# A change to a kernel

A Trainium2 kernel in raw Bass. Each change is traced through the code before it is run; then its result is given, and at the end why.

## The inputs

From the reference program:

~~~python
D_MODEL = 1024
BATCH = 1
SEQ = 1024
DEPTH = 1
CHUNK = 64
MIX_W = D_MODEL
MLSTM_HEADS = 4
MLSTM_DH = 3 * D_MODEL // 32
MLSTM_W = MLSTM_HEADS * MLSTM_DH
LRU_BLOCKS = 6
LRU_BW = D_MODEL // 16
LRU_W = LRU_BLOCKS * LRU_BW
LRU_CONV = 4
RG_C = 8.0
ATT_HEADS = 4
ATT_DH = D_MODEL // 16
ATT_W = ATT_HEADS * ATT_DH
IDX_HEADS = 4
IDX_DIM = 64
TOPK_MAX = 256
Q_BLOCK = CHUNK
D_FF = 11 * D_MODEL // 4
FFN_CONV = 3
EPS = 1e-6
IN_SPLITS = (MLSTM_W, MLSTM_W, MLSTM_W, MLSTM_W, MLSTM_HEADS, MLSTM_HEADS,
             LRU_W, LRU_W,
             ATT_W, ATT_W, ATT_W, IDX_HEADS * IDX_DIM, IDX_DIM, IDX_HEADS)
D_IN = sum(IN_SPLITS)
DEPTH_2 = 2
D_HEAD = 64
GRID_W = 64
Q_BLOCK_2 = 128
RMS_EPS = 1e-6
H_A = D_MODEL // (2 * D_HEAD)
WIN_R = 8
WIN_C = 16
H_B = D_MODEL // (2 * D_HEAD)
H_B_KV = H_B // 4
AXIAL_THETA = 10000.0
H_C = D_MODEL // (2 * D_HEAD)
Q_LORA = D_MODEL // 4
KV_LORA = D_MODEL // 8
C_NOPE = 64
C_ROPE = 32
C_V = 64
MLA_THETA = 10000.0
D_V = 2 * D_HEAD
def setup_inputs(seed=0):
    out = dict(first_inputs(seed))
    for name, value in second_inputs(seed + 1).items():
        if name != "x":
            out[name + "_2"] = value
    return out
def setup_inputs(seed=0):
    import zlib
    import numpy as np
    out = dict(_drawn_inputs(seed))
    spreads = {}
    factors = {'b_igate': 64.0,
     'lru_b_a': 8.0,
     'lru_b_x': 8.0,
     'ffn_conv_b': 6.252,
     'norm_e_2': 5.707,
     'gq_a_2': 8.0,
     'gk_a_2': 8.0,
     'rpb_a_2': 8.0,
     'gq_b_2': 8.0,
     'gk_b_2': 8.0,
     'g_cq_2': 8.0,
     'g_ckv_2': 8.0,
     'gq_c_2': 8.0,
     'gk_c_2': 8.0,
     'gq_d_2': 16.182,
     'gk_d_2': 13.519,
     'lam_q1_2': 64.0,
     'lam_k1_2': 64.0,
     'lam_q2_2': 4.682,
     'lam_k2_2': 64.0,
     'g_sub_d_2': 29.824}
    for name, (base, spread) in spreads.items():
        noise = np.random.default_rng([zlib.crc32(name.encode()), seed]).standard_normal(out[name].shape)
        drawn = base * np.exp(spread * noise) if base else spread * noise
        out[name] = __import__('jax').numpy.asarray(drawn.astype(out[name].dtype))
    for name, factor in factors.items():
        out[name] = (out[name] * factor).astype(out[name].dtype)
    return out
~~~

## The kernel

This version passes the check below. Parts that the changes do not touch are left out, as marked.

~~~python
from contextlib import ExitStack
import numpy as np
import concourse.bass as bass
from concourse import mybir
P = 128
S = 1024
D = 1024
KT = D // P
TT = S // P
# ... lines 10 to 15 stand in the diff
EPS = 1e-6
def shaped(a, shape):
    if len(shape) == 2:
        return a.rearrange("p (a b) -> p a b", b=shape[1])
    if len(shape) == 3:
        return a.rearrange("p (a b c) -> p a b c", b=shape[1], c=shape[2])
    if len(shape) == 4:
        return a.rearrange("p (a b c d) -> p a b c d", b=shape[1], c=shape[2], d=shape[3])
    return a
class Core:
    def __init__(self, nc, ctx, words, parts_words):
        self.nc, self.ctx = nc, ctx
        self.parts_words = parts_words
        self.arena = ctx.enter_context(nc.sbuf_tensor("arena", [P, words], F32))
        self.arena_at = nc.sbuf_base - 4 * words
        self.psum = ctx.enter_context(nc.psum_tensor("psum", [P, 8, HALF], F32))
        self.words, self.top = words, 0
        self.plain, self.parts_ctx = False, None
        self.open_parts("parts_mixer")
        self.free, self.used, self.total_cleared, self.arrivals = [], [], 0, 0
        self.pool_stored = [ctx.enter_context(nc.semaphore(f"pool_stored{s}")) for s in range(2)]
        self.pool_stored_count = [0, 0]
    def open_parts(self, name, dtype=None, split_words=0):
# ... lines 39 to 42 left out
        if split_words:
            self.splits = self.parts_ctx.enter_context(self.nc.sbuf_tensor(name + "_splits", [P, split_words], F32R))
        self.parts_size = self.parts_words - split_words
        self.parts = self.parts_ctx.enter_context(self.nc.sbuf_tensor(name, [P, self.parts_size], dtype or F32R))
        self.parts_at = (self.nc.sbuf_base - 4 * self.parts_words - self.arena_at) // 4
        self.parts_top = 0
    def placed(self, name, at, words, dtype):
        return self.nc.alloc_sbuf_tensor_at(name, [P, words], dtype, offset=self.arena_at + 4 * at)[:, :]
    def back_to(self, top):
        self.top = top
        if self.plain:
            self.parts_top = 0
    def take_parts(self, *shape):
# ... lines 56 to 59 left out
        return shaped(a, shape)
    def sem(self, name):
        if self.free:
            self.used.append(self.free.pop(0))
        else:
            self.used.append(self.ctx.enter_context(self.nc.semaphore(name)))
        return self.used[-1]
    def sems(self, name, n):
        return [self.sem(f"{name}{j}") for j in range(n)]
    def take(self, *shape):
        n = int(np.prod(shape))
        if self.plain and self.top + n > self.words:
            return self.take_parts(*shape)
        assert self.top + n <= self.words, (self.top, n)
        a = self.arena[:, self.top:self.top + n]
        self.top += n
        return shaped(a, shape)
class Region:
    def __init__(self, core, name, at, words):
        self.core, self.name, self.at, self.end, self.n = core, name, (at + 7) // 8 * 8, at + words, 0
    def take(self, *shape, dtype=F32):
        words = int(np.prod(shape))
        a = self.core.placed(f"{self.name}{self.n}", self.at, words, dtype)
        self.at, self.n = (self.at + words + 7) // 8 * 8, self.n + 1
        assert self.at <= self.end, (self.at, self.end)
        return shaped(a, shape)
# ... lines 86 to 96 left out
class Part(Stage):
    def __init__(self, done=(), sync=None, tensor=None, scalar=None, vector=None, gpsimd=None):
        self.done, self.methods = list(done), (sync, tensor, scalar, vector, gpsimd)
    def call(self, n, engine):
        if self.methods[n] is not None:
            self.methods[n](engine)
    def sync(self, sp):
        self.call(0, sp)
    def tensor(self, pe):
        self.call(1, pe)
    def scalar(self, act):
        self.call(2, act)
    def vector(self, dve):
        self.call(3, dve)
    def gpsimd(self, pool):
        self.call(4, pool)
class Handover(Stage):
    def __init__(self, core, arrived, opened, after):
        self.arrived, self.opened, self.after = arrived, opened, after
        self.cleared = core.used
        core.free, core.used = core.used + core.free, []
        core.total_cleared += len(self.cleared)
        self.open_at = core.total_cleared
        core.arrivals += 4
        self.arrive_at = core.arrivals
        core.arrivals += 4
        self.done = [(opened, self.open_at)]
# ... lines 124 to 132 left out
        for sem in self.cleared:
            pool.sem_clear(sem).then_inc(self.opened, 1)
        pool.wait_ge(self.opened, self.open_at)
class Retire(Stage):
    def __init__(self, core, arrived, opened, sems, after):
        self.arrived, self.opened, self.after, self.cleared = arrived, opened, after, list(sems)
        core.used = [sem for sem in core.used if all(sem is not gone for gone in self.cleared)]
        core.free = core.free + self.cleared
        core.total_cleared += len(self.cleared)
        self.open_at = core.total_cleared
        core.arrivals += 4
        self.arrive_at = core.arrivals
        self.done = [(opened, self.open_at)]
# ... lines 146 to 149 left out
    def clear(self, pool):
        hold(pool, self.after)
        pool.wait_ge(self.arrived, self.arrive_at)
        for sem in self.cleared:
            pool.sem_clear(sem).then_inc(self.opened, 1)
def hold(engine, conditions):
    for sem, value in conditions:
        engine.wait_ge(sem, value)
class NormTranspose(Stage):
    def __init__(self, core, name, x, gain, hT, after, parts_after, xs=None):
        self.in_place = xs is not None
        self.core, self.x, self.g, self.hT, self.after, self.parts_after = core, x, gain, hT, after, parts_after
# ... lines 162 to 234 left out
class SplitWeights(Stage):
    def __init__(self, core, name, w, blocks, width, users_per_block, after, parts_after):
        self.core, self.w, self.blocks, self.after, self.parts_after = core, w, blocks, after, parts_after
        self.users_per_block = users_per_block
        self.raw = core.take(2, KT * width)
        self.parts = core.take_parts(2, 2, KT, width)
        self.loaded = core.sems(f"{name}_w_loaded", 2)
        self.high_ready = core.sem(f"{name}_w_high_ready")
        self.low_ready = core.sems(f"{name}_w_low_ready", 2)
        self.used = core.sems(f"{name}_w_used", 2)
# ... lines 245 to 284 left out
class ProjectFeatures(Stage):
    def __init__(self, core, name, w, hT, out, blocks, after, w_after, parts_after):
        self.core, self.hT, self.out, self.after = core, hT, out, after
        self.blocks = blocks
        self.weights = SplitWeights(core, name, w, blocks, P, 2, w_after, parts_after)
        self.stage = core.take(2, S)
        self.act_out = core.sems(f"{name}_act_out", 2)
        self.stored = core.sems(f"{name}_stored", 2)
        self.done = [(self.stored[s], 1 + 16 * ((blocks + 1 - s) // 2)) for s in range(2)]
        self.multiplied = [(self.weights.used[s], 1 + 2 * ((blocks + 1 - s) // 2)) for s in range(2)]
# ... lines 295 to 324 left out
class ProjectTokens(Stage):
    def __init__(self, core, name, w, hT, out, blocks, width, after, w_after, parts_after, banks=(0, 1, 2, 3), stage_place=None):
        self.core, self.hT, self.after, self.banks = core, hT, after, banks
# ... lines 328 to 331 left out
        top = core.top
# ... lines 333 to 407 left out
class Attention(Stage):
    def __init__(self, core, name, steps, loads, stores, rounds, after, score_scale=1.0, zeros=(), aside=(None, None), splits=None):
        self.core, self.loads, self.stores, self.rounds, self.after = core, loads, stores, rounds, after
# ... lines 411 to 418 left out
        self.steps = [(s, st) for s in range(len(steps)) for st in steps[s]]
        self.N = len(self.steps)
# ... lines 421 to 455 left out
    def run(self, engine, order, aside=None):
        N = self.N
        def tiles(i, numbers, last=False):
            for n in numbers:
                def step(f, back, n=n):
# ... lines 461 to 532 left out
    def tensor(self, pe):
        N, ps = self.N, self.core.psum
# ... lines 535 to 538 left out
        def scores(i, n):
# ... lines 540 to 577 left out
    def scalar(self, act):
        N, ps = self.N, self.core.psum
# ... lines 580 to 582 left out
        def exps(i, n):
# ... lines 584 to 592 left out
            act.activation(self.p[:, n % 2, 0:keys], src, ACT.Exp, bias=self.nmax[:, n % 2:n % 2 + 1],
                           accum_out=self.total[:, n % 2:n % 2 + 1]).then_inc(self.expd, 1)
# ... lines 595 to 600 left out
    def vector(self, dve):
        N, ps = self.N, self.core.psum
# ... lines 603 to 606 left out
        def peak(i, n):
# ... lines 608 to 615 left out
            else:
                dve.sem_inc(self.peaks_begun, 1)
                dve.tensor_tensor_reduce(self.sb[:, n % 2, 0:keys], src, st["bias"], self.score_scale, -3.0e38, ALU.add, ALU.max, spot).then_inc(self.peaked, 1)
# ... lines 619 to 631 left out
        def finish(i, n):
            s, st = self.steps[n]
            if n == self.first_of[s]:
                dve.wait_ge(self.stage_free[s], i + 1)
            dve.wait_ge(self.attended, N * (i + 1) + n + 1)
            dve.wait_ge(self.inv_ready, N * i + n + 3)
            dv = st["v"][0].shape[-1]
            dve.tensor_scalar(st["out"], ps[:, 6 + n % 2, 0:dv], self.inv[:, n % 2:n % 2 + 1], None, ALU.mult).then_inc(self.finished, 1)
        self.run(dve, lambda step: (step(peak, 0), step(take_out, -1), step(finish, -2), step(inverse, -1)), self.vector_aside)
class WideAttention:
    BACK, GROUP = 6, 2
    def __init__(self, core, name, heads, dq, dv, q, k, v, out, loads_after, pe_after, act_after, own, raw, shared, kv_of_slot=False,
                 v_step=None, v_first=0, v_shared=False, aside=(None, None, None), out_sb=None):
        self.core, self.dq, self.dv = core, dq, dv
        self.loads_after, self.pe_after, self.act_after, self.ahead = loads_after, pe_after, act_after, None
        self.started = False
        self.rounds, self.N = heads // 2, 2 * TT
# ... lines 649 to 662 left out
        self.parted, self.begun = core.sems(f"{name}_parted", 2), s(f"{name}_begun")
# ... lines 664 to 701 left out
    def run(self, engine, order, aside=None):
        N, B = self.N, self.BACK
        def tiles(i, numbers, last=False):
            for n in numbers:
                def step(f, back, n=n):
# ... lines 707 to 738 left out
        rounds, N, G = self.rounds, self.N, self.G
# ... lines 740 to 759 left out
    def part(self, pool, i, s, n, whole, high, second, low, source):
        parted = self.parted[s]
        pool.sem_inc(self.begun, 1)
# ... lines 763 to 785 left out
    def tensor(self, pe):
        N, G, ps = self.N, self.G, self.core.psum
# ... lines 788 to 792 left out
        def scores(i, n):
# ... lines 794 to 850 left out
    def scalar(self, act):
        N, G, ps = self.N, self.G, self.core.psum
# ... lines 853 to 855 left out
        def exps(i, n):
# ... lines 857 to 860 left out
            act.activation(self.p[:, n % 2], src, ACT.Exp, bias=self.nmax[:, n % 2:n % 2 + 1],
                           accum_out=self.total[:, n % 4:n % 4 + 1]).then_inc(self.expd, 1)
# ... lines 863 to 868 left out
        def take(i, n):
            if n % 2:
                return
            act.wait_ge(self.attended, G * i + n // 2 + 3)
            act.wait_ge(self.backed, G * i + n // 2 + 1)
            act.activation(self.oT, ps[:, 6, 0:2 * P], ACT.Copy).then_inc(self.taken, 1)
# ... lines 875 to 879 left out
    def vector(self, dve):
        N, G, ps, dv = self.N, self.G, self.core.psum, self.dv
# ... lines 882 to 908 left out
        def finish(i, n):
# ... lines 910 to 925 left out
class Chain:
    def __init__(self, engine, sem, start=0):
        self.engine, self.sem, self.start, self.n = engine, sem, start, 0
    def __call__(self, instruction):
        instruction.then_inc(self.sem, 1)
        self.n += 1
        self.engine.wait_ge(self.sem, self.start + self.n)
def tokens(ap):
    return ap.rearrange("(t p) c -> p t c", p=P)
class Lru:
    F = 3
    def __init__(self, core, name, lx, lg, wa, wx, conv_w, conv_b, b_a, b_x, lam, out, places):
        F = self.F
        self.core, self.lx, self.lg, self.wa, self.wx, self.out = core, lx, lg, wa, wx, out
        self.conv_w, self.conv_b, self.b_a, self.b_x, self.lam = conv_w, conv_b, b_a, b_x, lam
        core.top = places[0]
        self.x = core.take(F, S)
        self.c = core.take(F, S)
        core.top = places[1]
# ... lines 945 to 948 left out
        core.top = places[2]
# ... lines 950 to 954 left out
        self.act_order, self.dve_order = s(f"{name}_act_order"), s(f"{name}_dve_order")
# ... lines 956 to 974 left out
    def clear(self, pool):
# ... lines 976 to 997 left out
        link = Chain(act, self.act_order)
        link(act.activation(self.t0, self.lam, ACT.Abs))
        link(act.activation(self.t0, self.t0, ACT.Exp, scale=-1.0))
# ... lines 1001 to 1020 left out
        link = Chain(dve, self.coef_order)
# ... lines 1022 to 1027 left out
        link = Chain(dve, self.conv_order)
# ... lines 1029 to 1042 left out
        link = Chain(dve, self.dve_order)
# ... lines 1044 to 1056 left out
class Mlstm:
    H, DH = 4, 96
    def __init__(self, core, name, q, k, gi, gf, v, mo, bi, bf, gain, scratch, out, rows_place):
        H, DH = self.H, self.DH
        self.core, self.q, self.k, self.gi, self.gf, self.v, self.mo = core, q, k, gi, gf, v, mo
        self.bi, self.bf, self.gain, self.scratch, self.out = bi, bf, gain, scratch, out
        self.em = core.take(H * TT)
        self.cs = core.take(H * TT)
        core.top = rows_place
# ... lines 1066 to 1069 left out
        self.act_order, self.dve_order = s(f"{name}_act_order"), s(f"{name}_dve_order")
# ... lines 1071 to 1076 left out
        self.scored, self.weighed, self.masked, self.multiplied = s(f"{name}_scored"), s(f"{name}_weighed"), s(f"{name}_masked"), s(f"{name}_multiplied")
# ... lines 1078 to 1082 left out
        self.N = 2 * TT
        self.loop_done = [(self.summed, 3 * self.N), (self.taken, 4 + 2 * self.N)]
    def place(self, core):
# ... lines 1086 to 1094 left out
        core.parts_top = base
# ... lines 1096 to 1098 left out
        core.parts_top = max(core.parts_top, base + 3 * 2 * S + 2 * TT * (DH + 1))
# ... lines 1100 to 1103 left out
    def store_row(self, sp):
        sp.wait_ge(self.gates_ready, 1)
        sp.dma_start(self.scratch, self.rows[5]).then_inc(self.rows_stored, 16)
        sp.wait_ge(self.rows_stored, 16)
    def load_heads(self, sp):
        DH, N = self.DH, self.N
        sp.wait_ge(self.ones_set, 1)
        with sp.Fori(0, 2) as i:
            for s in range(2):
# ... lines 1113 to 1117 left out
                row = self.scratch[bass.ds(h, 1), :]
                sp.dma_start(self.ab[:, s, :], row.rearrange("a t -> (a t)").partition_broadcast(P)).then_inc(self.loaded[s], 16)
# ... lines 1120 to 1129 left out
    def mask_diagonals(self, pool):
        pool.memset(self.vs[:, :, :, self.DH:self.DH + 1].rearrange("p a b c -> p (a b c)"), 1.0).then_inc(self.ones_set, 1)
        pool.sem_inc(self.masked, 2)
        with pool.Fori(0, 2) as i:
            for n in range(self.N):
# ... lines 1135 to 1137 left out
                pool.affine_select(out=w, in_=w, compare_op=ALU.is_ge, fill=0.0, base=0, pattern=[[1, P]],
                                   channel_multiplier=-1).then_inc(self.masked, 1)
# ... lines 1140 to 1143 left out
        for n, row in enumerate((self.rows[6], self.rows[7])):
# ... lines 1145 to 1149 left out
        N, ps, DH = self.N, self.core.psum, self.DH
# ... lines 1151 to 1171 left out
    def soften_forget_gates(self, act):
        link = Chain(act, self.act_order)
# ... lines 1174 to 1176 left out
        link(act.activation(t, t, ACT.Exp, scale=-1.0))
# ... lines 1178 to 1181 left out
    def weigh(self, act):
        N, ps, DH, H = self.N, self.core.psum, self.DH, self.H
# ... lines 1184 to 1211 left out
    def scan_gates(self, dve):
        link = Chain(dve, self.dve_order)
# ... lines 1214 to 1226 left out
    def take_columns(self, dve):
        ps, H = self.core.psum, self.H
        link = Chain(dve, self.columns_order)
        dve.wait_ge(self.columns_turned, 1)
# ... lines 1231 to 1237 stand in the diff
            for n in range(N):
                s, j = divmod(n, TT)
                if j == 0:
                    dve.wait_ge(self.summed, N * i + TT * (s + 1))
                dve.wait_ge(self.scored, N * i + n + 1)
                dve.wait_ge(self.masked, N * i + n + 3)
                w = S - j * P
                b = 2 * (n % 2)
# ... lines 1246 to 1254 stand in the diff
        link = Chain(dve, self.den_order)
        flat = "p h t e -> p (h t) e"
        dve.wait_ge(self.absolute, 1)
        link(dve.tensor_tensor(self.den, self.den, self.em, ALU.max))
# ... lines 1259 to 1261 left out
    def means(self, dve):
        link = Chain(dve, self.mean_order)
# ... lines 1264 to 1266 left out
    def normalize(self, dve):
        link = Chain(dve, self.end_order)
# ... lines 1269 to 1272 left out
    def gate(self, dve, h):
        DH = self.DH
        dve.wait_ge(self.og_ready, 1)
        g = self.gain[:, h * DH:(h + 1) * DH].unsqueeze(1).to_broadcast([P, TT, DH])
        dve.tensor_tensor(self.hn[:, h], self.hn[:, h], g, ALU.mult).then_inc(self.gained, 1)
# ... lines 1278 to 1284 stand in the diff
        H = self.H
        self.core, self.iq, self.ik, self.iw, self.scores, self.after = core, iq, ik, iw, scores, after
        self.qs = core.take(H, S)
        self.ks = core.take(S)
        self.wrow = core.take(S)[0:H]
        self.ws = core.take(TT, H)
        self.rel = core.take(2, S)
        s = core.sem
        self.zeroed, self.loaded = s(f"{name}_zeroed"), s(f"{name}_loaded")
        self.turned, self.weights_ready = s(f"{name}_turned"), s(f"{name}_weights_ready")
        self.scored, self.rectified, self.added = s(f"{name}_scored"), s(f"{name}_rectified"), s(f"{name}_added")
        self.cut = s(f"{name}_cut")
        self.padded = s(f"{name}_padded")
        self.done = [(self.cut, TT), (self.padded, 1)]
    def gpsimd(self, pool):
# ... lines 1300 to 1303 left out
        pool.memset(self.scores[0][:, P:2 * P], OUT_OF_REACH).then_inc(self.padded, 1)
# ... lines 1305 to 1339 left out
    def vector(self, dve):
# ... lines 1341 to 1344 left out
        for t in range(TT):
            keys = (t + 1) * P
            w = self.scores[t][:, 0:keys]
# ... lines 1348 to 1351 left out
                    dve.wait_ge(self.added, n)
                    dve.scalar_tensor_tensor(out=w, in0=self.rel[:, n % 2, 0:keys], scalar=self.ws[:, t, h:h + 1],
                                             in1=w, op0=ALU.mult, op1=ALU.add).then_inc(self.added, 1)
                else:
                    dve.tensor_scalar(w, self.rel[:, n % 2, 0:keys], self.ws[:, t, h:h + 1], None, ALU.mult).then_inc(self.added, 1)
# ... lines 1357 to 1394 stand in the diff
        self.x_after, self.gate_after = x_after if x_after is not None else after, gate_after if gate_after is not None else after
        self.core, self.sources, self.gate, self.catT, self.after = core, sources, gate, catT, after
        self.tiles = [(first + k) for src, first in sources for k in range(src.shape[1] // P)]
        self.cols = len(self.tiles) * P
        self.xs = core.take(TT, self.cols)
# ... lines 1400 to 1406 left out
        self.n = 2 * len(self.tiles)
# ... lines 1408 to 1416 left out
    def load_x(self, sp):
        hold(sp, self.x_after)
        for h in range(2):
            rows = slice(h * HALF, (h + 1) * HALF)
            at = 0
            for src, _ in self.sources:
# ... lines 1423 to 1430 left out
    def scalar(self, act):
# ... lines 1432 to 1436 left out
        for n in range(self.n) if self.split else range(0, self.n, 2):
            h, k = divmod(n, len(self.tiles))
            act.wait_ge(self.turned, n + 1)
            if self.split:
                act.activation(self.catT[:, 0, self.tiles[k], h * HALF:(h + 1) * HALF], self.core.psum[:, n % 8, :], ACT.Copy).then_inc(self.act_out, 1)
                continue
            act.activation(self.catT[:, self.tiles[k], h * HALF:(h + 1) * HALF], self.core.psum[:, n % 8, :], ACT.Copy).then_inc(self.act_out, 1)
    def vector(self, dve):
# ... lines 1445 to 1450 left out
        for n in range(self.n) if self.split else range(1, self.n, 2):
            h, k = divmod(n, len(self.tiles))
            if self.split:
                high, low = (self.catT[:, part, self.tiles[k], h * HALF:(h + 1) * HALF] for part in range(2))
# ... lines 1455 to 1458 left out
            dve.tensor_copy(self.catT[:, self.tiles[k], h * HALF:(h + 1) * HALF], self.core.psum[:, n % 8, :]).then_inc(self.dve_out, 1)
    def tensor(self, pe):
        hold(pe, self.after)
        for n in range(self.n):
            h, k = divmod(n, len(self.tiles))
# ... lines 1464 to 1475 left out
class OutProject(Stage):
    def __init__(self, core, name, actT, w, x, out, gain, after, loads=(), parts=None, w_after=None, ws=None, w_apart=False):
        self.core, self.actT, self.w, self.x, self.out, self.gain, self.after, self.loads = core, actT, w, x, out, gain, after, list(loads)
# ... lines 1479 to 1533 left out
    def scalar(self, act):
# ... lines 1535 to 1537 left out
        for t in range(TT):
# ... lines 1539 to 1543 left out
            act.activation(self.ys[:, t % 2], self.sum_of(t), ACT.Square, accum_out=spot).then_inc(self.squared, 1)
# ... lines 1545 to 1569 left out
class OutProjectSplit(Stage):
    BLOCKS, WIDTH = 4, 256
    def __init__(self, core, name, w, catT, x, out, xs, after, x_after, w_after, parts_after):
        self.core, self.catT, self.x, self.out, self.xs = core, catT, x, out, xs
        self.after, self.x_after = after, x_after
        self.weights = SplitWeights(core, name, w, self.BLOCKS, self.WIDTH, TT, w_after, parts_after)
        self.x_loaded = core.sems(f"{name}_x_loaded", 2)
        self.added = core.sem(f"{name}_added")
        self.stored = core.sem(f"{name}_stored")
        self.done = [(self.stored, 32)]
# ... lines 1580 to 1614 left out
class FfnUp(Stage):
    def __init__(self, core, name, w, hT, conv_w, conv_b, actT, after, w_after, parts_after):
        self.core, self.hT, self.conv_w, self.conv_b, self.actT, self.after = core, hT, conv_w, conv_b, actT, after
        self.tiles = actT.shape[2]
        self.early = None
        self.weights = SplitWeights(core, name, w, 2 * self.tiles, P, 1, w_after, parts_after)
        self.cs = core.take(2, S)
        s = core.sem
        self.tapped, self.lagged, self.conved, self.gelued, self.result = (
            s(f"{name}_{x}") for x in ("tapped", "lagged", "conved", "gelued", "result"))
        self.multiplied = [(self.weights.used[s], 1 + self.tiles) for s in range(2)]
        self.done = [(self.result, 1 + self.tiles)] + self.multiplied
# ... lines 1627 to 1689 left out
class FfnDown(Stage):
    RING, SPOT = 3, (0, 4)
    def __init__(self, core, name, up, w, x, out, post_gain, col_gain, hT, wring, aring, small):
        self.core, self.up, self.w, self.x, self.out, self.post_gain, self.col_gain, self.hT = core, up, w, x, out, post_gain, col_gain, hT
# ... lines 1694 to 1702 left out
        self.squared, self.rooted, self.inverted, self.drained = (s(f"{name}_{n}") for n in ("squared", "rooted", "inverted", "drained"))
# ... lines 1704 to 1708 left out
    def step(self, n):
# ... lines 1710 to 1717 left out
        at = self.SPOT[g] + 2 * j
# ... lines 1719 to 1721 left out
        at = self.SPOT[g] + 8 + 2 * j
# ... lines 1723 to 1840 left out
    def order(self, engine, split, drain, finish, part):
# ... lines 1842 to 1844 left out
        drain(engine, 0), drain(engine, 1), finish(engine, 0), drain(engine, 2)
# ... lines 1846 to 1851 left out
        drain(engine, 4), finish(engine, 4), drain(engine, 5)
# ... lines 1853 to 1860 left out
    def scalar(self, act):
        act.wait_ge(self.eps_set, 1)
        def drain(act, t):
            spot = self.ss[:, t:t + 1]
            act.wait_ge(self.summed, t + 1)
            act.activation(self.junk, self.sum_of(t), ACT.Square, accum_out=spot).then_inc(self.squared, 1)
            act.wait_ge(self.squared, t + 1)
            act.activation(spot, spot, ACT.Sqrt, scale=1.0 / D, bias=self.eps).then_inc(self.rooted, 1)
        def finish(act, t):
            spot = self.ss2[:, t:t + 1]
            act.wait_ge(self.added, t + 1)
            act.activation(self.junk, self.x_of(t), ACT.Square, accum_out=spot).then_inc(self.squared2, 1)
            act.wait_ge(self.squared2, t + 1)
            act.activation(spot, spot, ACT.Sqrt, scale=1.0 / D, bias=self.eps).then_inc(self.rooted2, 1)
            act.wait_ge(self.inverted2, t + 1)
            act.activation(self.y_of(t), self.x_of(t), ACT.Copy, scale=spot).then_inc(self.scaled, 1)
        def part(act, h, k):
            source, high, _ = self.parts_of(h, k)
            act.wait_ge(self.turned, 8 * h + k + 1)
            act.activation(high, source, ACT.Copy, scale=self.col_gain[:, k:k + 1]).then_inc(self.high_out, 1)
        self.order(act, self.high, drain, finish, part)
# ... lines 1882 to 1884 left out
    def vector(self, dve):
# ... lines 1886 to 1893 left out
        def finish(dve, t):
            spot = self.ss2[:, t:t + 1]
            dve.wait_ge(self.drained, t + 1)
            dve.wait_ge(self.x_loaded[t // 4], 16)
            dve.tensor_tensor(self.x_of(t), self.x_of(t), self.y_of(t), ALU.add).then_inc(self.added, 1)
            dve.wait_ge(self.rooted2, t + 1)
            dve.reciprocal(spot, spot).then_inc(self.inverted2, 1)
# ... lines 1901 to 1905 left out
        self.order(dve, self.low, drain, finish, part)
        for k in range(KT):
            part(dve, 1, k)
class Constants(Stage):
    def __init__(self, core, identity, columns, rows):
        self.core = core
        self.identity, self.columns, self.rows = identity, columns, rows
        core.ident = core.take(P)
        self.cols = core.take(columns.shape[1])
        self.wide = core.take(rows.shape[0])
        self.loaded = core.sem("constants_loaded")
        self.done = [(self.loaded, 48)]
# ... lines 1918 to 1921 left out
class GainRows(Stage):
    def __init__(self, core, rows, after):
        self.rows, self.after = rows, after
        self.wide = core.take(rows.shape[0])
        self.loaded = core.sem("gains_loaded")
        self.done = [(self.loaded, 16)]
# ... lines 1928 to 1930 left out
def dense_attention(core, name, heads, dq, dv, q, k, v, out, after, masks=None, scale=1.0, kv_of_slot=False,
# ... lines 1932 to 1935 left out
    steps, loads, stores = [], [], []
# ... lines 1937 to 1945 left out
        def at(i, d, head=head):
# ... lines 1947 to 1962 left out
    return Attention(core, name, steps, loads, stores, half, after, score_scale=scale, zeros=zeros, aside=aside, splits=splits)
# ... lines 1964 to 1966 left out
class GainScales(Stage):
    def __init__(self, core, row, after):
        self.core, self.row, self.after = core, row, after
        self.dots = core.take(2)
        self.neg_lam = core.take(1)
        self.products = core.take(2, 64)
        s = core.sem
        self.dotted, self.expd, self.subtracted, self.scaled = s("lam_dotted"), s("lam_expd"), s("lam_subtracted"), s("gains_scaled")
        self.done = [(self.scaled, 6)]
    def vector(self, dve):
        row = self.row
# ... lines 1978 to 1981 left out
        for name, scale in (("gq_a_2", 64 ** -0.5), ("gq_b_2", 64 ** -0.5), ("gq_d_2", 64 ** -0.5), ("gq_c_2", 96 ** -0.5),
                            ("g_sub_d_2", 1.0 - LAM_INIT)):
            dve.tensor_scalar(row[name], row[name], scale, None, ALU.mult).then_inc(self.scaled, 1)
# ... lines 1985 to 1991 left out
class HeadPrep:
    def __init__(self, core, name, segments, sources, ropes, table, outputs, after, first_bank=0):
        self.first_bank = first_bank
        self.core, self.segments, self.sources, self.ropes, self.table, self.outputs, self.after = (
            core, segments, sources, ropes, table, outputs, after)
# ... lines 1997 to 2021 left out
        at, head = 0, 0
# ... lines 2023 to 2025 left out
    def load(self, sp, i, s):
        sp.wait_ge(self.turned, self.G * (2 * i + s + 1))
        here = bass.ds((i * 2 + s) * P, P)
        for first, heads, src in self.sources:
            if heads is None:
                sp.dma_start(self.xs[:, s, first:first + src.shape[1]], src[here, :]).then_inc(self.loaded[s], 16)
            else:
                n, step, w = heads
# ... lines 2034 to 2052 left out
    def scalar_take_out(self, act, i, s):
        act.wait_ge(self.stored[s], 16 * self.G * i + 1)
        for g in range(0, self.G, 2):
            first, d, blocks, _, _ = self.groups[g]
# ... lines 2057 to 2064 left out
        first, heads, width, offset, pairs, half, at = rope
# ... lines 2066 to 2078 left out
        for at, head, n, d, _ in self.parts():
# ... lines 2080 to 2082 left out
        for at, head, n, d, _ in self.parts():
# ... lines 2084 to 2088 left out
        for at, head, n, d, gain in self.parts():
# ... lines 2090 to 2094 left out
    def rotate(self, dve, i, s):
        tile = 2 * i + s
        dve.wait_ge(self.gained, tile + 1)
        for rope in self.ropes:
            x, y, cos, _, _, _, _ = self.rope_views(s, rope)
# ... lines 2100 to 2103 left out
        for rope in self.ropes:
            x, y, _, _, _, _, _ = self.rope_views(s, rope)
# ... lines 2106 to 2108 left out
    def vector_take_out(self, dve, i, s):
        for g in range(1, self.G, 2):
            first, d, blocks, _, _ = self.groups[g]
# ... lines 2112 to 2115 left out
        first, heads, width, offset, pairs, half, at = rope
# ... lines 2117 to 2119 left out
    def multiply_sines(self, pool, i, s):
        tile = 2 * i + s
        pool.wait_ge(self.gained, tile + 1)
        for rope in self.ropes:
            x, _, _, sin, pairs, half, heads = self.rope_views(s, rope)
# ... lines 2125 to 2137 left out
        for g, (first, d, blocks, _, _) in enumerate(self.groups):
# ... lines 2139 to 2145 left out
class ProjectAndPrepare(Stage):
    UNITS = 4
    def __init__(self, project, prep, sync_aside=None):
        assert project.blocks * TT >= self.UNITS * (TT + 2) and project.blocks % 2 == 0
        self.project, self.prep, self.sync_aside = project, prep, sync_aside
        self.steps = project.blocks * TT // self.UNITS
        self.done = project.done + prep.done
        self.multiplied = project.multiplied
# ... lines 2154 to 2215 left out
class NeighbourBias:
    H, DR, DC = 8, 2 * WIN_R - 1, 2 * WIN_C - 1
    def __init__(self, core, rpb, window, skew, out, after):
        self.core, self.rpb, self.window, self.skew, self.out, self.after = core, rpb, window, skew, out, after
        self.N = self.H * self.DR
        self.PAD = 2 * GRID_W - 1
        self.padded = core.take(self.PAD)
        self.outside = core.take(GRID_W)
        s = core.sem
        self.zeroed, self.loaded, self.skewed, self.read, self.masked, self.stored = (
            s(f"nbias_{x}") for x in ("zeroed", "loaded", "skewed", "read", "masked", "stored"))
        self.done = [(self.stored, 16)]
    def place(self, core):
        self.bias = core.take(4, self.DR, GRID_W)
    def clear(self, pool):
# ... lines 2231 to 2249 left out
    def store(self, sp):
        sp.wait_ge(self.masked, 4)
        sp.dma_start(self.out.rearrange("a p c -> p a c"), self.bias.rearrange("p a r c -> p a (r c)")).then_inc(self.stored, 16)
    def mask(self, dve):
        dve.wait_ge(self.read, 16 * self.H)
        for a in range(4):
            dve.tensor_tensor(self.bias[:, a], self.bias[:, a], self.outside.unsqueeze(1).to_broadcast([P, self.DR, GRID_W]),
                              ALU.add).then_inc(self.masked, 1)
def neighbour_attention(core, name, q, k, v, bias, out, after):
# ... lines 2259 to 2263 left out
    steps, loads, stores = [], [], []
# ... lines 2265 to 2286 left out
    return Attention(core, name, steps, loads, stores, 2, after, zeros=zeros)
class Latents(Stage):
    CQ, CKV, Q, KV = 256, 128, 768, 1024
    def __init__(self, core, name, cq_ckv, g_cq, g_ckv, w_q, w_kv, out, after):
        self.core, self.src, self.w_q, self.w_kv, self.after = core, cq_ckv, w_q, w_kv, after
# ... lines 2292 to 2380 left out
class DiffCombine:
    H, DV = 4, 128
    ROOT_OF_LARGEST = float(np.sqrt(np.finfo(np.float32).max))
    def __init__(self, core, name, src, neg_lam, gain, out_sb, after):
        self.core, self.src, self.neg_lam, self.gain, self.out_sb, self.after = core, src, neg_lam, gain, out_sb, after
        self.xs = core.take(TT, 2 * self.DV)
        self.peak, self.inv, self.total, self.root, self.var = (core.take(TT) for _ in range(5))
        s = core.sem
        self.loaded = s(f"{name}_loaded")
        self.divided, self.squared, self.mean_ready, self.rooted, self.result = (
            s(f"{name}_{x}") for x in ("divided", "squared", "mean_ready", "rooted", "result"))
        self.begun = s(f"{name}_begun")
        self.combined, self.averaged, self.scaled = s(f"{name}_combined"), s(f"{name}_averaged"), s(f"{name}_scaled")
        self.done = [(self.result, 1 + self.H)]
# ... lines 2395 to 2402 left out
    def place(self, i):
# ... lines 2404 to 2408 left out
    def combine(self, dve, i):
        link = Chain(dve, self.combined, 4 * i)
        dve.wait_ge(self.loaded, 16 * i + 16)
        dve.sem_inc(self.begun, 1)
# ... lines 2413 to 2425 left out
    def scale(self, dve, i):
        link = Chain(dve, self.scaled, 5 * i)
        dve.wait_ge(self.rooted, 2 * i + 2)
        dve.sem_inc(self.begun, 1)
        link(dve.reciprocal(self.var, self.var))
        link(dve.tensor_tensor(self.root, self.root, self.peak, ALU.mult))
        link(dve.tensor_scalar(self.root, self.root, self.ROOT_OF_LARGEST, None, ALU.is_lt))
        link(dve.tensor_tensor(self.var, self.var, self.root, ALU.mult))
        link(dve.tensor_tensor(self.place(i), self.first(), self.wide(self.var), ALU.mult))
        dve.tensor_tensor(self.place(i), self.place(i), self.gain.unsqueeze(1).to_broadcast([P, TT, self.DV]),
                          ALU.mult).then_inc(self.result, 1)
    def square(self, act, i):
        act.wait_ge(self.divided, i + 1)
        act.activation(self.place(i), self.first(), ACT.Square).then_inc(self.squared, 1)
# ... lines 2440 to 2455 left out
IQ, IK, MI, MF, IW, AQ, AK, MQ, MK, LX, LG = 0, 256, 320, 324, 328, 332, 588, 844, 1228, 1612, 1996
MV, MO, AV = 0, 384, 768
def build(nc, a, stop=None):
    with ExitStack() as ctx:
        core = Core(nc, ctx, 28600, 24576)
        scratch = lambda name, *shape: nc.dram_tensor(name, list(shape), F32, kind="Internal").ap()
        stages = []
        arrived, opened = [ctx.enter_context(nc.semaphore(n)) for n in ("section_arrived", "section_opened")]
        def add(stage):
            stages.append(stage)
            return stage
        const = add(Constants(core, a["identity"], a["columns"], a["mlstm_norm"]))
        col, row = {}, {}
# ... lines 2469 to 2472 left out
        row["mlstm_norm"] = const.wide
        start = core.top
        feat = scratch("mix_features", 19 * P, S)
        tok = scratch("mix_tokens", S, 1024)
        hybrid = scratch("mix_branches", S, 640)
        lru_out = scratch("lru_out", 384, S)
        gates = scratch("mlstm_gates", 4, S)
        x1 = scratch("x1", S, D)
        masks = [core.take(max(t + 1, 2) * P) for t in range(TT)]
# ... lines 2482 to 2486 left out
        norm1 = add(NormTranspose(core, "norm1", a["x"], col["norm_mix_pre"], hT, const.done, []))
        feat0.after = norm1.done
        add(feat0)
        core.top = top_place
        scores = add(TopScores(core, "scores", feat[IQ:IQ + 256], feat[IK:IK + 64], feat[IW:IW + 4], masks, feat0.done))
# ... lines 2492 to 2498 stand in the diff
        add(Part(sync=mlstm.load_gates, scalar=mlstm.soften_forget_gates, vector=mlstm.scan_gates))
        add(feat1)
        add(Part(scalar=mlstm.invert_peaks))
        core.top, core.parts_top = top_place, parts_base
        tok1 = add(ProjectTokens(core, "tok1", a["w_in_t"], hT, tok, 4, 256, feat1.done, scores.done, feat0.multiplied + feat1.multiplied))
        lru = Lru(core, "lru", feat[LX:LX + 384], feat[LG:LG + 384], a["lru_w_a"], a["lru_w_x"], col["lru_conv_w"],
                  col["lru_conv_b"], col["lru_b_a"], col["lru_b_x"], col["lru_lambda"], lru_out, (feat1_place, base, base + 14 * S))
        def load_lru(sp):
            hold(sp, feat1.done)
            lru.load(sp)
        def columns_to_rows(sp):
            mlstm.store_row(sp)
            sp.wait_ge(mlstm.columns_turned, 1)
            lru.load_gate(sp)
        def lru_gates(pe):
            hold(pe, [(mlstm.multiplied, 3 * mlstm.N), (mlstm.taken, 4 + 2 * mlstm.N)])
            lru.make_gates(pe)
# ... lines 2516 to 2524 stand in the diff
        loop_after = tok1.done + tok1.multiplied
        def mlstm_loads(sp):
            hold(sp, loop_after)
            mlstm.load_heads(sp)
        def mlstm_masks(pool):
            hold(pool, loop_after)
            mlstm.mask_diagonals(pool)
# ... lines 2532 to 2542 stand in the diff
        for h in range(mlstm.H):
            vector_pieces[12 + h] = lambda dve, h=h: mlstm.gate(dve, h)
        scalar_pieces = {0: mlstm.absolutes, 2: mlstm.output_gates, 3: mlstm.squares, 8: mlstm.roots}
        recurrence = []
        def dsa_vector_aside(dve, i, n):
            if not recurrence:
                recurrence.append(lru.recur(dve))
# ... lines 2550 to 2559 left out
        dsa = add(dense_attention(core, "dsa", 4, 64, 64, feat[AQ:AQ + 256], feat[AK:AK + 256], tok[:, AV:AV + 256],
                                  hybrid[:, 384:640], mlstm.loop_done + choose.done + lru.gates_done, masks=masks, scale=64 ** -0.5,
                                  aside=(dsa_scalar_aside, dsa_vector_aside)))
        add(Part(sync=lru.store))
        add(Part(sync=mlstm.store))
# ... lines 2565 to 2567 left out
        turn1 = add(GateTranspose(core, "turn1", [(hybrid[:, 0:384], 0), (hybrid[:, 384:640], 6)], None, catT, mlstm.done + dsa.done + lru.done))
        out1 = add(OutProject(core, "out1", catT, a["w_out_k"], a["x"], x1, a["norm_mix_post"], turn1.done,
                              loads=[(catT[:, 3:6], lru_out.rearrange("(f p) t -> p f t", p=P))], ws=w_out, w_after=lru.done))
# ... lines 2571 to 2581 left out
        aring = [core.take_parts(2, HALF) for _ in range(2)]
        wring += [shaped(up.weights.parts[:, n].rearrange("p a k f -> p (a k f)"), (2, S)) for n in range(2)]
        core.top = (core.top + 7) // 8 * 8
        aring.append(shaped(core.placed("down_parts", core.top, 2 * HALF, F32R), (2, HALF)))
        core.top += 2 * HALF
        small = core.take(2 * TT + 1)
        x2 = scratch("x2", S, D)
# ... lines 2589 to 2592 left out
        x3, out = scratch("x3", S, D), a["out"]
        e_tok = scratch("e_tokens", S, 3328)
        e_heads = scratch("e_heads", 1664, S)
        attended = scratch("e_attended", S, D)
# ... lines 2597 to 2602 left out
        for name, n in ROWS:
            row[name] = gains.wide[:, at:at + n]
            at += n
        scales = GainScales(core, row, gains.done)
        start = core.top
        start_e = scales.done
        bias = scratch("e_bias", 4, P, (2 * WIN_R - 1) * GRID_W)
        biases = NeighbourBias(core, a["rpb_a_2"], a["window"], scratch("e_skew", 120, 64 * 127), bias, gains.done)
# ... lines 2611 to 2650 left out
        place = core.top
# ... lines 2652 to 2747 left out
        def _(sp):
# ... lines 2749 to 2752 left out
        def _(pe):
# ... lines 2754 to 2756 left out
        def _(act):
# ... lines 2758 to 2760 left out
        def _(dve):
# ... lines 2762 to 2764 left out
        def _(pool):
# ... lines 2766 to 2773 left out
def lay_out(v):
# ... lines 2775 to 2781 left out
    order = np.r_[3080:3400, 1536:1544, 3400:3404, 2312:2824, 0:768, 1544:2312, 0:52]
# ... lines 2783 to 2826 left out
~~~

## The check

Each version is built for the chip and then run in the instruction-level simulator with its race detector on. The run must end, and the outputs must be finite and agree with the reference within bounds. A version can fail by a data race, a semaphore race, a deadlock, NaN or inf, wrong values, a read of memory that it has not written, or a refusal by the build. The simulator fills memory that was never written with NaN and refuses most reads of bytes that still belong to an earlier tile. The race detector takes semaphore waits and drains, with what follows from them, as order. Queue order serves between TensorE's matmuls and transposes, except in the row-tile case below; on another engine it does not order a compute instruction's write after an earlier compute instruction's read, whatever the distance. It also counts as data races, when nothing orders them, two engines on one PSUM bank and 32-partition quadrant, reads included; two matmuls from different row tiles of one tiling mode into one bank and quadrant; and two Pool instructions in which different Q7 cores both read or both write the same 16 partitions, the cores being counted from each operand's start partition. A wait on an engine's compute instruction covers its earlier compute instructions. Most reads of SBUF or PSUM bytes last written under another tensor's name are refused, padding included.

## Change 1, to the kernel above

~~~diff
--- before.py
+++ after.py
@@ -10,6 +10,7 @@
 HALF = 512
 F32 = mybir.dt.float32
 F32R = mybir.dt.float32r
+I32 = mybir.dt.int32
 ACT = mybir.ActivationFunctionType
 ALU = mybir.AluOpType
 AX = mybir.AxisListType
@@ -1231,7 +1232,7 @@
         turned = ps[:, 7, 0:2 * TT * H].rearrange("p (n t h) -> p n h t", n=2, h=H)
         link(dve.tensor_copy(self.em.rearrange("p (h t) -> p h t", h=H), turned[:, 1]))
         dve.tensor_copy(self.cs.rearrange("p (h t) -> p h t", h=H), turned[:, 0]).then_inc(self.columns_ready, 1)
-    def apply_weights(self, dve, select):
+    def apply_weights(self, dve):
         N, ps, DH = self.N, self.core.psum, self.DH
         dve.sem_inc(self.multiplied, N)
         with dve.Fori(0, 2) as i:
@@ -1246,9 +1247,6 @@
                 dve.scalar_tensor_tensor(out=self.pt[:, s, self.offset[j]:self.offset[j] + w],
                                          in0=ps[:, b:b + 2, :].rearrange("p a b -> p (a b)")[:, 0:w], scalar=float(DH) ** -0.5,
                                          in1=self.w[:, n % 2, 0:w], op0=ALU.mult, op1=ALU.mult).then_inc(self.multiplied, 1)
-                select(i, n)
-            for n in range(N):
-                select(i, N + n)
     def wide(self, spots):
         return spots.unsqueeze(2).to_broadcast([P, self.H * TT, self.DH])
     def divide(self, dve):
@@ -1278,7 +1276,6 @@
         dve.wait_ge(self.gained, h + 1)
         dve.tensor_tensor(self.hn[:, h], self.hn[:, h], self.og[:, h], ALU.mult).then_inc(self.result, 1)
 OUT_OF_REACH = -3.0e38
-CHOSEN = -3.4e38
 class TopScores(Stage):
     H, DH, CHUNK = 4, 64, 64
     def __init__(self, core, name, iq, ik, iw, scores, after):
@@ -1357,38 +1354,53 @@
             dve.wait_ge(self.added, self.H * (t + 1))
             dve.memset(self.scores[t][0:self.CHUNK, keys - self.CHUNK:keys], OUT_OF_REACH).then_inc(self.cut, 1)
 class TopSelect:
-    TOP = 256
-    def __init__(self, core, name, scores):
-        self.core, self.scores = core, scores
-        self.best = core.take(8)
-        self.dve_order, self.masked, self.begun = core.sem(f"{name}_dve_order"), core.sem(f"{name}_masked"), core.sem(f"{name}_begun")
-        self.steps = 0
+    TOP, BITS = 256, 31
+    def __init__(self, core, name, scores, scratch):
+        self.core, self.scores, self.scratch = core, scores, scratch
+        self.tiles = [t for t in range(TT) if (t + 1) * P > self.TOP]
+        n = len(self.tiles)
+        at = (core.top + 7) // 8 * 8
+        self.bits, self.step = (core.placed(f"{name}_{x}", at + 8 * j, n, I32) for j, x in enumerate(("bits", "step")))
+        core.top = at + 16
+        self.count, self.wanted = core.take(n), core.take(n)
+        self.order, self.masked = core.sem(f"{name}_order"), core.sem(f"{name}_masked")
         self.done = [(self.masked, TT)]
-    def half_round(self, dve, t, k):
-        w = self.scores[t]
-        if k % 2 == 0:
-            last = dve.max(self.best, w)
-        else:
-            last = dve.match_replace(w, self.best, w, CHOSEN)
-        last.then_inc(self.dve_order, 1)
-    def select(self, dve, tiles):
-        for t in tiles:
-            w = self.scores[t][:, 0:(t + 1) * P]
-            if w.shape[1] > self.TOP:
-                for k in range(self.TOP // 4):
-                    self.half_round(dve, t, k)
-                    self.steps += 1
-                    dve.wait_ge(self.dve_order, self.steps)
-                self.finish(dve, t)
+    def row(self, t):
+        return self.scores[t][:, 0:(t + 1) * P]
+    def count_from(self, dve, link, op):
+        for j, t in enumerate(self.tiles):
+            w = self.row(t)
+            last = dve.tensor_scalar(self.scratch[:, 0, 0:w.shape[1]], w, self.bits[:, j:j + 1].bitcast(F32), None, op, ALU.add,
+                                     accum_out=self.count[:, j:j + 1])
+        link(last)
+    def select(self, dve):
+        link = Chain(dve, self.order)
+        for t in range(TT):
+            if t not in self.tiles:
+                w = self.row(t)
+                dve.tensor_scalar(w, w, OUT_OF_REACH, OUT_OF_REACH, ALU.is_equal, ALU.mult).then_inc(self.masked, 1)
+        link(dve.memset(self.bits.bitcast(F32), 0.0))
+        self.count_from(dve, link, ALU.is_ge)
+        link(dve.tensor_scalar(self.step, self.count, float(self.TOP), -1.0, ALU.is_lt, ALU.mult))
+        link(dve.tensor_scalar(self.bits, self.step, 1 << (self.BITS - 1), None, ALU.bitwise_xor))
+        for b in reversed(range(self.BITS)):
+            self.count_from(dve, link, ALU.is_ge)
+            link(dve.tensor_scalar(self.step, self.count, float(self.TOP), float(1 << b), ALU.is_lt, ALU.mult))
+            if b:
+                link(dve.scalar_tensor_tensor(out=self.bits, in0=self.bits, scalar=1 << (b - 1), in1=self.step, op0=ALU.bitwise_xor,
+                                              op1=ALU.bitwise_xor))
             else:
-                dve.tensor_scalar(w, w, OUT_OF_REACH, OUT_OF_REACH, ALU.is_equal, ALU.mult).then_inc(self.masked, 1)
-    def finish(self, dve, t):
-        w = self.scores[t]
-        dve.tensor_scalar(w, w, CHOSEN, OUT_OF_REACH, ALU.not_equal, ALU.mult).then_inc(self.masked, 1)
-    def step_in_loop(self, dve, t, i, k, steps):
-        dve.wait_ge(self.dve_order, self.steps + steps * i + k)
-        dve.sem_inc(self.begun, 1)
-        self.half_round(dve, t, k)
+                link(dve.tensor_tensor(self.bits, self.bits, self.step, ALU.bitwise_xor))
+        self.count_from(dve, link, ALU.is_gt)
+        link(dve.tensor_scalar(self.wanted, self.count, -1.0, float(self.TOP), ALU.mult, ALU.add))
+        for j, t in enumerate(self.tiles):
+            w, bar = self.row(t), self.bits[:, j:j + 1].bitcast(F32)
+            equal, place = (self.scratch[:, n, 0:w.shape[1]] for n in range(2))
+            link(dve.tensor_scalar(equal, w, bar, None, ALU.is_equal))
+            link(dve.tensor_tensor_scan(place, equal, equal, 0.0, ALU.add, ALU.max))
+            link(dve.scalar_tensor_tensor(out=equal, in0=place, scalar=self.wanted[:, j:j + 1], in1=equal, op0=ALU.is_le, op1=ALU.mult))
+            link(dve.scalar_tensor_tensor(out=w, in0=w, scalar=bar, in1=equal, op0=ALU.is_gt, op1=ALU.add))
+            dve.tensor_scalar(w, w, 0.0, OUT_OF_REACH, ALU.is_equal, ALU.mult).then_inc(self.masked, 1)
 class GateTranspose(Stage):
     def __init__(self, core, name, sources, gate, catT, after, x_after=None, gate_after=None, gs=None, x_ready=None):
         self.x_loaded_apart, self.gate_loaded_apart = x_after is not None, gate_after is not None
@@ -2492,7 +2504,7 @@
         feat1_place = core.top
         feat1 = ProjectFeatures(core, "feat1", a["w_in_f"][3:19], hT, feat[3 * P:], 16, scores.done, norm1.done, [])
         core.top = feat1_place + 2 * 3 * S
-        choose = TopSelect(core, "choose", masks)
+        choose = TopSelect(core, "choose", masks, shaped(core.arena[:, feat1_place + 4 * S:feat1_place + 6 * S], (2, S)))
         mlstm = Mlstm(core, "mlstm", feat[MQ:MQ + 384], feat[MK:MK + 384], feat[MI:MI + 4], feat[MF:MF + 4],
                       tok[:, MV:MV + 384], tok[:, MO:MO + 384], col["b_igate"][0:4], col["b_fgate"][0:4],
                       row["mlstm_norm"], gates, hybrid[:, 0:384], base)
@@ -2516,9 +2528,9 @@
         def lru_sigmoids(act):
             hold(act, [(mlstm.columns_turned, 1), (mlstm.rows_stored, 16)])
             lru.sigmoids_and_roots(act)
-        add(Part(sync=load_lru, vector=lambda dve: choose.select(dve, range(0, 6)), gpsimd=lru.clear))
+        add(Part(sync=load_lru, vector=choose.select, gpsimd=lru.clear))
         add(Part(vector=lru.convolve))
-        add(Part(sync=columns_to_rows, vector=lambda dve: choose.select(dve, range(6, 7))))
+        add(Part(sync=columns_to_rows))
         add(Part(tensor=mlstm.turn_columns, vector=mlstm.take_columns))
         core.open_parts("above_mixer", F32)
         mlstm.place(core)
@@ -2532,11 +2544,7 @@
         def mlstm_products(pe):
             hold(pe, [(mlstm.columns_ready, 1)] + tok1.taken_out)
             mlstm.multiply(pe)
-        def mlstm_weights(dve):
-            mlstm.apply_weights(dve, lambda i, k: choose.step_in_loop(dve, TT - 1, i, k, 2 * mlstm.N))
-            dve.wait_ge(choose.dve_order, choose.steps + choose.TOP // 4)
-            choose.finish(dve, TT - 1)
-        add(Part(sync=mlstm_loads, tensor=mlstm_products, scalar=mlstm.weigh, vector=mlstm_weights, gpsimd=mlstm_masks))
+        add(Part(sync=mlstm_loads, tensor=mlstm_products, scalar=mlstm.weigh, vector=mlstm.apply_weights, gpsimd=mlstm_masks))
         add(Part(tensor=lru_gates, scalar=lru_sigmoids, gpsimd=lru.gate_input, vector=lru.coefficients))
         add(Part(sync=mlstm.load_output_gate))
         vector_pieces = {0: mlstm.divide, 5: mlstm.means, 10: mlstm.normalize}
~~~

### Trace

1. Hunks in the diff's order.
 - `I32` is added.
 - `apply_weights` loses `select` and the tail loop of selects.
 - `CHOSEN` goes.
 - `TopSelect` is rewritten: new `bits`, `step` (int32, placed), `count`, `wanted` (arena), a two-row `scratch`, and semaphore `order`; `masked` stays; `best`, `begun` and `dve_order` go.
 - `choose` receives arena words `feat1_place + 4S` to `+ 6S` as scratch.
 - The first Part runs the whole `choose.select`; `columns_to_rows` loses its vector half; `mlstm_weights` goes and `mlstm.apply_weights` is passed directly.

2. Places of the new small tensors. `tiles` holds t = 2..7, so n = 6. `at` is rounded up to 8 words, `bits` takes words at..at+5, `step` at+8..at+13, `core.top = at + 16`, then 6 + 6 words. The old code took 8 words, so the growth is 20 to 27 words. `em` and `cs` shift upward by that amount. `rows_place` is still `base`, and the definition of `base` is left out, so no total can be formed. `bits` is first written by `memset` through a bitcast of its own handle, and `step` by the first `is_lt` operation. Both are written under their own names before any read.

3. Who owns the scratch? `feat1` takes raw 2 * 8 * 128 = 2048 words (2S), then stage 2S, so it ends at `feat1_place + 4S`. Scratch begins there and ends at +6S, where `choose` starts. `Lru` takes x at 0..3S and c at 3S..6S from the same place, so scratch is the upper two rows of `lru.c`. `load_lru` loads during the same Part; by its name and the layout, x lies clear of scratch. `lru.convolve`, which runs on VectorE after `select`, is the natural writer of c. The bodies of `lru.load` and `lru.clear` are left out.

4. Can `convolve` overwrite scratch while it is still being read? The last scratch reader for t = 7 is `link(dve.scalar_tensor_tensor(out=w, ... in1=equal ...))`. `link` increments `order` and waits for it. The unlinked operation after it touches only w, so c is free when `convolve` begins.

5. Input order. `select` reads all score rows, last written by VectorE's `cut` memsets. `feat1` and `tok1` come before this Part in program order. `feat1` is given `scores.done`, whose `(cut, TT)` is 8, as its `after`. The hold itself is left out, but the old `select` started in the same position. The pad columns 128..255 of `scores[0]`, written by Pool, are outside `row(0)`, which is 128 wide.

6. Counting race. In `count_from`, j = 0 writes `scratch[:, 0, 0:384]`, j = 1 writes 0:512, up to 0:1024, and only the last is linked. Does any write follow an unwaited read? Scratch is only written here, `w` and `bits` are only read, and each `count` column is separate. What remains is write after write on one in-order VectorE queue; the check's stated exception is a write after an earlier read. One wait on the last instruction covers the earlier five. The next pass writes `count` only after the operation reading it has been linked.

7. First trip of the search. `bits` = 0.0 and count = number of w ≥ 0. With count ≥ 256, `step` is 0 (a signed zero converts to integer 0) and `bits` = 0x40000000, which is 2.0. With count < 256, `step` = -1 = 0xFFFFFFFF and `bits` = 0xBFFFFFFF, about -2.0. For b = 30 with too few, `step` = 2^30 and XOR with 2^29 and 2^30 gives 0x20000000 or 0xDFFFFFFF. With enough, it gives 0x60000000 or 0x9FFFFFFF. In both signs, taking the trial bit raises the float, so the direction is right.

8. Middle and last trips. At b = 15, a failed trial is undone by `step` = 32768 and 2^14 is tried next. At b = 0, `tensor_tensor` XOR removes 1 if the trial fails. All 31 magnitude bits are decided. Each `float(1 << b)` is a power of two, exact in fp32 and in int32 up to 2^30. The Trainium skill (DVE: scalar operands, raw-bit mode, write accounting and state across instructions) says XOR acts on raw bits and an immediate there is a raw 32-bit pattern. Arithmetic and bitwise ALU operations are never mixed in one instruction, so conversion through fp32 touches only exact powers and -1.

9. Can a trial be NaN? A positive trial reaches exponent 255 only if 256 scores exceed enormous values. In the negative branch, 0xDFFFFFFF is about -3.7e19. Tile 2 has 384 keys and at most 64 cut to -3e38, leaving 320 in reach, so that trial succeeds for ordinary scores and the search moves upward. Neither path compares with NaN.

10. Ties. `wanted` = 256 - count(w > bar). The scan computes max(state + e, e), a running count of equal keys. `place <= wanted`, times `equal`, keeps the earliest ties. Then (w > bar) + kept is 1 for 256 keys and 0 for the rest, and the final `is_equal 0` times -3e38 gives zero or out-of-reach. That is the mask the old `finish` produced. With bar = 0.0, zero ties are handled identically. Counts up to 1024 are exact.

11. In-place uses: `equal` out with `equal` as `in1`, and `w` out with `w` in, are same-offset elementwise operations on fp32. Between tiles every reader of `equal` and `place` has been linked. The scan writes `place`, apart from its inputs. `bits` as a per-partition scalar is a bitcast of one column in SBUF, legal for VectorE. All operands start at partition 0, so the quadrant hazard does not arise.

12. Semaphores. `order` totals 3 + 1 + 62 + 2 + 24 = 92 and has one incrementer and waiter. `masked` gets 2 + 6 = 8, matching `(self.masked, TT)` used by `dsa`.

13. Removed waits. In `apply_weights` the selects waited on `dve_order`, which also covered earlier multiplies. Are those needed? `pt` reuse still waits `summed, N*i + TT*(s+1)`. The printed PSUM read waits `scored`, its w operand waits `masked`, and `multiplied` still starts with N and counts once per n. PE and ACT do not name any removed semaphore. `Part(sync=columns_to_rows)` needs no vector half.

14. Weighing. Numbers, ties, counts and chains all come out. The riskiest new access is scratch inside `lru.c`; the linked `scalar_tensor_tensor` closes it against `convolve`. Residual doubt sits with the unlinked overlapping writes in `count_from`, integer immediates in the builder, and the omitted body of `lru.clear`. The forecast is a pass.

Verdict before the run: it passes the check (chance of passing: 74 in 100).

### Result

The version failed with a data race.

~~~text
RaceCondition: Single-core race (core 0)
WRITE(arena) without proper synchronization with prior op WRITE(arena) which is DVE instruction #82, but this WRITE is only synchronized with DVE instructions through #81.
Prior Instruction I-19011 : DVE TensorScalarPtr wait:S[choose_order]>=1 out=[dt.float32@arena_set+25994:[[28600, 128], [1, 384]], dt.float32@arena_set+28064:[[28600, 128], [1, 1]]] in=[dt.float32@arena_set+1258:[[28600, 128], [1, 384]], dt.float32@choose_bits_49_set:[[6, 128], [1, 1]]] op0=AluOpType.is_ge reverse0=False op1=AluOpType.add reverse1=False apply_transpose=False is_tensor_scalar_addr=False is_scalar_tensor_tensor=False is_tensor_tensor_scan=False negate_second_output=False 
Current Instruction I-19012 : DVE TensorScalarPtr out=[dt.float32@arena_set+25994:[[28600, 128], [1, 512]], dt.float32@arena_set+28065:[[28600, 128], [1, 1]]] in=[dt.float32@arena_set+1642:[[28600, 128], [1, 512]], dt.float32@choose_bits_49_set+1:[[6, 128], [1, 1]]] op0=AluOpType.is_ge reverse0=False op1=AluOpType.add reverse1=False apply_transpose=False is_tensor_scalar_addr=False is_scalar_tensor_tensor=False is_tensor_tensor_scan=False negate_second_output=False 
~~~

## Trying a fix

The message names two writes of the arena from word 25994: I-19011, 384 wide (t = 2), then I-19012, 512 wide (t = 3). Their accumulators, 28064 and 28065, differ. I-19011 waited for `choose_order` 1, the increment of `memset`; I-19012 carries no wait and is ordered only through instruction #81. In `count_from` every tile writes its comparison to `scratch[:, 0, ...]`, but `link(last)` stands after the loop. Step 6 of the trace saw these writes and let VectorE queue order serve; the detector wants a wait there too. Each count needs the previous one's completion before it reuses the row. Six separate float32 rows would need more than the two rows given, so linking inside the loop fits. The printed selection loop already links each scratch write.

~~~diff
--- before.py
+++ after.py
@@ -1371,7 +1371,6 @@
         for j, t in enumerate(self.tiles):
             w = self.row(t)
-            last = dve.tensor_scalar(self.scratch[:, 0, 0:w.shape[1]], w, self.bits[:, j:j + 1].bitcast(F32), None, op, ALU.add,
-                                     accum_out=self.count[:, j:j + 1])
-        link(last)
+            link(dve.tensor_scalar(self.scratch[:, 0, 0:w.shape[1]], w, self.bits[:, j:j + 1].bitcast(F32), None, op, ALU.add,
+                                   accum_out=self.count[:, j:j + 1]))
     def select(self, dve):
         link = Chain(dve, self.order)
~~~

Each write of scratch row 0 now follows a wait on the previous one, in all 33 passes. `order` reaches 1 + 198 + 2 + 62 + 1 + 24 = 288, and `Chain` counts this itself; the old `dve_order` went to 384. No space changes. The run stopped in the first pass, so the integer XOR immediates, the accumulated counts and the left-out `lru.clear` beside scratch remain untested. These keep some doubt, but a pass is likelier. Chance of passing: 77 in 100.

The patched version passed the check.

The run confirms that one wait after each count ends the race, and that the XOR immediates, the counts and `lru.clear` beside the scratch raise no failure in the simulator; it was not run on a chip. The patch cures the fault: every pair of row 0 writes is now ordered. No other printed place needs the same mend.

## Why change 1 failed

The rule that decides is in the check: waits and drains, with what follows from them, give order, and queue order serves between TensorE instructions, except across row tiles. The message shows that it does not order these two VectorE writes to the same bytes; they need a wait or a drain between them. The replaced code had one after every `half_round`, on `dve_order`.

Likely checker only, not run on a chip: no instruction reads the comparison results of a counting pass, whichever write lands last.

The trace in hindsight. Step 6 found the exact overlap and closed it with "one in-order VectorE queue". It read the check's sentence on a write after an earlier read as the only exception, but queue order for write after write on VectorE was never granted.

In the printed code, `FfnDown` writes `self.junk` on ScalarE and then has `act.wait_ge(self.squared, t + 1)` before going on; the read of `spot` needs that wait too, and the same wait orders a later write of `self.junk`. Step 14 named the "unlinked overlapping writes" as a doubt but forecast a pass. Its statements that the chains come out and that the scratch inside `lru.c` is the riskiest new access are false: the chain in `count_from` left five of six writes without a wait, and that is where the run failed.

Step 12 also miscounts. In the failing version `order` gets 4 links before the loop, 3 × 31 = 93 in it, 2 after and 4 × 6 = 24 for the tiles, 123 in all and not 92. The patched version adds 5 in each of 33 passes, which gives 288. `Chain` counts for itself, so the slip changes nothing.

To carry over. When a change adds several instructions on an engine other than TensorE with a single wait at the end, check that their outputs are disjoint or that a wait or a drain orders each two that overlap: this checker asks for that order even if nobody reads the bytes.
